# A change to a kernel

A Trainium2 kernel in Tile. Each change is traced through the code before it is run; then its result is given, and at the end why.

## The reference

~~~python
import numpy as np
def setup_inputs():
    num_nodes, in_features, out_features = 4096, 64, 64
    num_edges = 50000
    n_heads = 4
    return {
        "x": np.random.randn(num_nodes, in_features).astype(np.float32),
        "edge_index": np.random.randint(0, num_nodes, (2, num_edges)).astype(np.int32),
        "weight": np.random.randn(n_heads, in_features, out_features).astype(np.float32) * 0.02,
        "att_src": np.random.randn(n_heads, out_features).astype(np.float32) * 0.02,
        "att_dst": np.random.randn(n_heads, out_features).astype(np.float32) * 0.02,
    }
def reference(x: np.ndarray, edge_index: np.ndarray, weight: np.ndarray,
              att_src: np.ndarray, att_dst: np.ndarray) -> np.ndarray:
    num_nodes, in_features = x.shape
    n_heads, _, out_features = weight.shape
    x_proj = np.zeros((n_heads, num_nodes, out_features), dtype=np.float32)
    for h in range(n_heads):
        x_proj[h] = x @ weight[h]
    src_nodes = edge_index[0]
    dst_nodes = edge_index[1]
    num_edges = len(src_nodes)
    edge_scores = np.zeros((n_heads, num_edges), dtype=np.float32)
    for h in range(n_heads):
        src_att = np.sum(x_proj[h, src_nodes] * att_src[h], axis=-1)
        dst_att = np.sum(x_proj[h, dst_nodes] * att_dst[h], axis=-1)
        edge_scores[h] = src_att + dst_att
    edge_scores = np.where(edge_scores > 0, edge_scores, 0.2 * edge_scores)
    output = np.zeros((n_heads, num_nodes, out_features), dtype=np.float32)
    for h in range(n_heads):
        for i in range(num_edges):
            dst = dst_nodes[i]
            src = src_nodes[i]
            output[h, dst] += np.exp(edge_scores[h, i]) * x_proj[h, src]
    for h in range(n_heads):
        for dst in range(num_nodes):
            edges_to_dst = np.where(dst_nodes == dst)[0]
            if len(edges_to_dst) > 0:
                total = np.sum(np.exp(edge_scores[h, edges_to_dst]))
                output[h, dst] /= (total + 1e-8)
    return output.transpose(1, 0, 2).reshape(num_nodes, -1).astype(np.float32)
import numpy as _np_drawn
_drawn = setup_inputs
def setup_inputs():
    _np_drawn.random.seed(189195722)
    return _drawn()
~~~

## The kernel

This version passes the check below.

~~~python
import dataclasses
from contextlib import ExitStack
import numpy as np
import concourse.bass as bass
import concourse.tile as tile
from concourse import mybir
from concourse._compat import with_exitstack
from concourse.masks import make_identity
P = 128
ALPHA = 0.2
F32 = mybir.dt.float32
BF16 = mybir.dt.bfloat16
I32 = mybir.dt.int32
OP = mybir.AluOpType
ACTF = mybir.ActivationFunctionType
AX = mybir.AxisListType.X
PSUM = bass.MemoryType.PSUM
L = 512
RUN = 8
NR = P // RUN
RL = RUN * L
W1 = 256
W2 = 128
BD = 125
KPAD = float(1 << 24)
def av(a, off, *dims):
    return dataclasses.replace(a, offset=a.offset + off, ap=[list(a.ap[0])] + [list(d) for d in dims])
@with_exitstack
def kernel_body(ctx: ExitStack, tc: tile.TileContext, x: bass.AP, edge_index: bass.AP,
                         weight: bass.AP, att_src: bass.AP, att_dst: bass.AP, out: bass.AP):
    nc = tc.nc
    V, S, G, T = nc.vector, nc.scalar, nc.gpsimd, nc.tensor
    N, Din = x.shape
    H, _, Dout = weight.shape
    E = edge_index.shape[1]
    NB = N // P
    ND = -(-N // BD)
    NI = -(-ND // 8)
    SG = N // NR
    C = H * Dout
    CW = C + H
    XC = Din + 2 * H
    assert (N, Din, H, Dout) == (4096, 64, 4, 64)
    E0, rem = divmod(E, P)
    EL = E0 + (rem > 0)
    assert EL <= L
    t64 = edge_index.tensor
    ei = dataclasses.replace(t64, shape=[t64.shape[0], t64.shape[1], 2], dtype=I32).ap()
    skey1 = nc.dram_tensor("gat_sorted1", (1, P * L + W1), F32).ap()
    skey2 = nc.dram_tensor("gat_sorted2", (1, P * L + W2), I32).ap()
    bin_dram = nc.dram_tensor("gat_bins", (8 * NI, 2, NR, W2), BF16).ap()
    cst = ctx.enter_context(tc.tile_pool(name="cst", bufs=1))
    order = ExitStack()
    order.enter_context(tc.manual_schedule())
    eS = cst.tile([P, EL, 2], I32)
    eD = cst.tile([P, EL, 2], I32)
    EH = EL // 2
    for e in (slice(0, EH), slice(EH, E0)):
        for t, k, eng in ((eS, 0, nc.sync), (eD, 1, nc.scalar)):
            eng.dma_start(out=t[:, e, :], in_=ei[k, 0:P * E0, :].rearrange("(p e) c -> p e c", p=P)[:, e, :])
    if rem:
        r0 = rem // 32 * 32
        V.memset(eS[r0:P, E0, :], N)
        V.memset(eD[r0:P, E0, :], 0)
        for t, k, eng in ((eS, 0, nc.sync), (eD, 1, nc.scalar)):
            eng.dma_start(out=t[0:rem, E0, :], in_=ei[k, P * E0:E, :])
    pidx = cst.tile([P, 1], I32)
    G.iota(pidx[:], pattern=[[1, 1]], base=0, channel_multiplier=1)
    io = cst.tile([P, P], I32)
    G.iota(io[:], pattern=[[1, P]], base=0, channel_multiplier=0)
    ident = cst.tile([P, P], F32)
    make_identity(nc, ident[:])
    def bits(name, shift, mask):
        i = cst.tile([P, 1], I32, name=f"{name}_i")
        f = cst.tile([P, 1], F32, name=f"{name}_f")
        V.tensor_scalar(out=i[:], in0=pidx[:], scalar1=shift, scalar2=mask, op0=OP.logical_shift_right,
                        op1=OP.bitwise_and)
        G.tensor_copy(out=f[:], in_=i[:])
        return f
    sj = []
    for j in range(3):
        f = bits(f"b{j}", j, 1)
        G.tensor_scalar(out=f[:], in0=f[:], scalar1=-2.0, scalar2=1.0, op0=OP.mult, op1=OP.add)
        sj.append(f)
    sig = cst.tile([P, 1], F32)
    G.tensor_tensor(out=sig[:], in0=sj[0][:], in1=sj[1][:], op=OP.mult)
    G.tensor_tensor(out=sig[:], in0=sig[:], in1=sj[2][:], op=OP.mult)
    ioF = cst.tile([P, P], F32)
    V.tensor_copy(out=ioF[:], in_=io[:])
    nb1 = cst.tile([P, NR + 1], F32)
    V.tensor_scalar(out=nb1[:], in0=ioF[:, 0:NR + 1], scalar1=-float(SG), scalar2=0.5, op0=OP.mult, op1=OP.add)
    p8 = bits("p8", 3, 15)
    p16 = bits("p16", 4, 7)
    pm16 = bits("pm16", 0, 15)
    pm8 = bits("pm8", 0, 7)
    eps = cst.tile([P, H], BF16)
    one = cst.tile([P, P], BF16)
    nil = cst.tile([P, H], BF16)
    G.memset(one[:], 1.0)
    for t in (eps, nil):
        G.memset(t[:], 0.0)
    left = np.float32(1e-8)
    for i in range(3):
        term = left.astype(mybir.dt.np(BF16))
        G.memset(eps[32 * i:32 * i + 1, :], float(term))
        left = left - term.astype(np.float32)
    goff = cst.tile([P, 1], F32)
    G.tensor_scalar(out=goff[:], in0=p8[:], scalar1=-float(SG * N), scalar2=None, op0=OP.mult)
    nb2 = cst.tile([P, ND + 1], F32)
    G.tensor_scalar(out=nb2[:], in0=ioF[:, 0:ND + 1], scalar1=-float(BD * SG), scalar2=-float(N * SG), op0=OP.mult,
                    op1=OP.max)
    G.tensor_scalar(out=nb2[:], in0=nb2[:], scalar1=0.5, scalar2=None, op0=OP.add)
    pF = cst.tile([P, 2], F32)
    G.tensor_copy(out=pF[:, 0:1], in_=pidx[:])
    G.tensor_scalar(out=pF[:, 1:2], in0=pF[:, 0:1], scalar1=float(P), scalar2=None, op0=OP.add)
    off1 = cst.tile([P, 2], F32)
    for i in range(2):
        G.tensor_scalar(out=off1[:, i:i + 1], in0=pm8[:], scalar1=float(RL), scalar2=float(8 * i * RL),
                        op0=OP.mult, op1=OP.add)
    off2 = cst.tile([P, 1], F32)
    G.tensor_scalar(out=off2[:], in0=pm16[:], scalar1=float(RL), scalar2=None, op0=OP.mult)
    boff = cst.tile([P, NI], F32)
    pg = cst.tile([P, 1], F32)
    G.tensor_scalar(out=pg[:], in0=pm16[:], scalar1=-float(N), scalar2=None, op0=OP.mult)
    for i in range(NI):
        G.tensor_scalar(out=boff[:, i:i + 1], in0=p16[:], scalar1=-float(BD), scalar2=-float(8 * i * BD),
                        op0=OP.mult, op1=OP.add)
        G.tensor_tensor(out=boff[:, i:i + 1], in0=boff[:, i:i + 1], in1=pg[:], op=OP.add)
    m16 = cst.tile([P, 16], F32)
    G.tensor_scalar(out=m16[:], in0=ioF[:, 0:16], scalar1=p8[:, 0:1], scalar2=None, op0=OP.is_equal)
    m8 = cst.tile([P, 8], F32)
    G.tensor_scalar(out=m8[:], in0=ioF[:, 0:8], scalar1=p16[:, 0:1], scalar2=None, op0=OP.is_equal)
    sel1 = cst.tile([P, 2, P], F32)
    for i in range(2):
        G.tensor_scalar(out=sel1[:, i, :], in0=av(ioF[:], 8 * i, [0, 16], [1, 8]), scalar1=p8[:, 0:1], scalar2=None,
                        op0=OP.is_equal)
    sel2 = cst.tile([P, P], F32)
    G.tensor_scalar(out=sel2[:], in0=av(ioF[:], 0, [0, 8], [1, 16]), scalar1=p8[:, 0:1], scalar2=None,
                    op0=OP.is_equal)
    pad = cst.tile([1, W1], F32)
    G.memset(pad[:], KPAD)
    nc.gpsimd.dma_start(out=skey1[0:1, P * L:P * L + W1], in_=pad[:])
    padi = cst.tile([1, W2], I32)
    G.tensor_copy(out=padi[:], in_=pad[:, 0:W2])
    nc.gpsimd.dma_start(out=skey2[0:1, P * L:P * L + W2], in_=padi[:])
    identb = cst.tile([P, P], BF16)
    xa = cst.tile([P, NB, XC], BF16)
    AB = P + 2 * H
    adb = cst.tile([P, ND, AB], BF16)
    Wbd = cst.tile([P, 2, P], F32)
    ws1 = cst.tile([P, 2], F32)
    we1 = cst.tile([P, 2], F32)
    ws2 = cst.tile([P, NI], F32)
    we2 = cst.tile([P, NI], F32)
    most = cst.tile([1, 2], I32)
    class Sorter:
        def __init__(self, pool, first):
            self.a = [first, pool.tile([P, L], F32, name="sA"), pool.tile([P, L], F32, name="sB")]
            self.cur = 0
            self.y = pool.tile([P, L], F32, name="sY")
            self.z = pool.tile([P, L], F32, name="sZ")
        def step(self):
            s = self.a[self.cur]
            self.cur = 2 if self.cur == 1 else 1
            return s, self.a[self.cur]
        def flip(self, k, width=L):
            s, d = self.step()
            h = 1 << (k - 1)
            n = width >> k
            V.tensor_tensor(out=av(d[:], 0, [2 * h, n], [1, h]), in0=av(s[:], 0, [2 * h, n], [1, h]),
                            in1=av(s[:], 2 * h - 1, [2 * h, n], [-1, h]), op=OP.min)
            V.tensor_tensor(out=av(d[:], h, [2 * h, n], [1, h]), in0=av(s[:], h, [2 * h, n], [1, h]),
                            in1=av(s[:], h - 1, [2 * h, n], [-1, h]), op=OP.max)
        def half(self, j, width=L, to=None):
            s, d = self.step()
            d = to or d
            h = 1 << j
            n = width >> (j + 1)
            for o, op in ((0, OP.min), (h, OP.max)):
                V.tensor_tensor(out=av(d[:], o, [2 * h, n], [1, h]), in0=av(s[:], 0, [2 * h, n], [1, h]),
                                in1=av(s[:], h, [2 * h, n], [1, h]), op=op)
        def opposed(self, j):
            s, d = self.step()
            h = 1 << j
            n = L >> (j + 1)
            for o, op in ((0, OP.min), (h, OP.max)):
                V.scalar_tensor_tensor(out=av(d[:], o, [2 * h, n], [1, h]), in0=av(s[:], h, [2 * h, n], [1, h]),
                                       scalar=-1.0, in1=av(s[:], 0, [2 * h, n], [1, h]), op0=OP.mult, op1=op)
        def rows(self, first, n=L):
            w8 = -(-n // 8) * 8
            w128 = n // 128 * 128 if n % 128 <= 8 else L
            for k in range(first, 10):
                w = w8 if k <= 3 else w128 if k <= 7 else L
                self.flip(k, w)
                for j in range(k - 2, -1, -1):
                    self.half(j, w if k <= 7 or j > 6 else w128 if j > 2 else w8)
                if k == 3:
                    kept = self.cur
                if k == 7 and first <= 3:
                    assert self.cur == kept
        def turn(self):
            s, d = self.step()
            V.transpose(out=d[:], in_=s[:])
        def runs(self, to=None):
            s, d = self.step()
            V.stream_shuffle(out=self.z[:], in_=s[:], mask=[p ^ 1 for p in range(32)])
            V.tensor_scalar(out=self.y[:], in0=s[:], scalar1=sig[:, 0:1], scalar2=None, op0=OP.mult)
            V.scalar_tensor_tensor(out=d[:], in0=av(self.z[:], L - 1, [-1, L]), scalar=sig[:, 0:1], in1=self.y[:],
                                   op0=OP.mult, op1=OP.min)
            s, d = self.step()
            V.tensor_scalar(out=d[:], in0=s[:], scalar1=sj[0][:, 0:1], scalar2=None, op0=OP.mult)
            for j in range(8, -1, -1):
                self.half(j)
            for m in range(1, 3):
                self.turn()
                self.opposed(m)
                for j in range(m - 1, -1, -1):
                    self.half(j)
                self.turn()
                for j in range(8, -1, -1):
                    self.half(j, to=to if m == 2 and j == 0 else None)
            return to or self.a[self.cur]
    def store(skey, t):
        nc.sync.dma_start(out=skey[0, 0:P * L].rearrange("(p e) -> p e", p=P), in_=t[:])
    def below(pool, v, n, nbnd, nt, room):
        sgn = pool.tile([P, room + 1], F32, name="sgn")
        G.memset(sgn[:, 0:1], float(n))
        junk = pool.tile([P, n], F32, name="junk")
        for b in range(1, nt + 1):
            S.activation(out=junk[:], in_=v, func=ACTF.Sign, bias=nbnd[:, b:b + 1], scale=1.0,
                         accum_out=sgn[:, b:b + 1])
        if room > nt:
            S.copy(out=sgn[:, nt + 1:room + 1], in_=av(sgn[:], nt, [0, room - nt]))
        return sgn
    def bounds(pool, pp, sgn, nt, n, sels, off, mask, nk, ws, we):
        ni = ws.shape[1] // len(sels)
        for i, sel in enumerate(sels):
            ps = pp.tile([P, nt + 1], F32, name=f"cnt_ps{i}")
            T.matmul(out=ps[:], lhsT=sel, rhs=sgn[:], start=True, stop=True)
            cnt = pool.tile([P, nt + 1], F32, name=f"cnt{i}")
            V.tensor_scalar(out=cnt[:], in0=ps[:], scalar1=-0.5, scalar2=RUN * n / 2, op0=OP.mult, op1=OP.add)
            for o, t in ((0, ws), (1, we)):
                pick = pool.tile([P, ni, nk], F32, name=f"pick{i}{o}")
                V.tensor_tensor(out=pick[:], in0=av(cnt[:], o, [nk, ni], [1, nk]),
                                in1=av(mask[:], 0, [0, ni], [1, nk]), op=OP.mult)
                V.tensor_reduce(out=t[:, i * ni:(i + 1) * ni], in_=pick[:], axis=AX, op=OP.add)
                V.tensor_tensor(out=t[:, i * ni:(i + 1) * ni], in0=t[:, i * ni:(i + 1) * ni],
                                in1=av(off[:], i, [0, ni]), op=OP.add)
    def longest(pool, pp, ws, we, k):
        mx = pool.tile([P, ws.shape[1]], F32, name=f"mx{k}")
        V.tensor_tensor(out=mx[:], in0=we[:], in1=ws[:], op=OP.subtract)
        mx1 = pool.tile([P, 1], F32, name=f"mxr{k}")
        V.tensor_reduce(out=mx1[:], in_=mx[:], axis=AX, op=OP.max)
        mx_ps = pp.tile([1, P], F32, name=f"mx_ps{k}")
        T.transpose(out=mx_ps[:], in_=mx1[:], identity=ident[:])
        V.tensor_reduce(out=most[:, k:k + 1], in_=mx_ps[:], axis=AX, op=OP.max)
    def room(k, n):
        return nc.values_load(most[0:1, k:k + 1], min_val=0, max_val=RUN * n,
                              skip_runtime_bounds_check_because="a count of a run's edges")
    def fetch(pool, skey, start, n, to, what):
        w = start.shape[1]
        wi = pool.tile([P, w], I32, name=f"wi{what}")
        V.tensor_copy(out=wi[:], in_=start)
        for i in range(w):
            G.indirect_dma_start(out=to[:, i * n:(i + 1) * n], out_offset=None, in_=skey[:, :],
                                 in_offset=bass.IndirectOffsetOnAxis(ap=wi[:, i:i + 1], axis=1))
    def group(pool, pp, start):
        raw = pool.tile([P, L], F32, name="raw")
        fetch(pool, skey1, start, W1, raw, 1)
        kr = pool.tile([P, L], F32, name="kr")
        S.activation(out=kr[:], in_=raw[:], func=ACTF.Identity, bias=goff[:, 0:1])
        sgn = below(pool, kr[:], L, nb2, ND, 8 * NI)
        so = Sorter(pool, raw)
        so.rows(9)
        ki = pool.tile([P, L], I32, name="ki")
        store(skey2, so.runs(ki))
        bounds(pool, pp, sgn, 8 * NI, L, [sel2[:]], off2, m8, 8, ws2, we2)
    def tables(pr, pps, pp1):
        S.copy(out=identb[:], in_=ident[:])
        xf = pr.tile([P, NB, Din], F32)
        nc.scalar.dma_start(out=xf[:], in_=x.rearrange("(b p) d -> p b d", p=P))
        wS = pr.tile([Din, H, Dout], F32)
        nc.scalar.dma_start(out=wS[:], in_=weight.rearrange("h c o -> c h o"))
        attbd = pr.tile([P, 2, 4], F32)
        G.memset(attbd[:], 0.0)
        for h in range(H):
            for k, a in enumerate((att_src, att_dst)):
                nc.gpsimd.dma_start(out=attbd[(h % 2) * 64:(h % 2) * 64 + 64, h // 2, 2 * k + h % 2:2 * k + h % 2 + 1],
                                    in_=a[h:h + 1, :].rearrange("a o -> o a"))
        G.memset(Wbd[:], 0.0)
        for h in range(H):
            hh = h % 2
            nc.gpsimd.dma_start(out=Wbd[hh * 64:hh * 64 + 64, h // 2, hh * 64:hh * 64 + 64], in_=weight[h, :, :])
        uv = pr.tile([Din, 2, H], F32)
        for i in range(2):
            ps = pps.tile([P, Din], F32, tag="pp")
            T.transpose(out=ps[:], in_=wS[:, 2 * i:2 * i + 2, :], identity=ident[0:Din, 0:Din])
            wT = pr.tile([P, Din], F32, name=f"wT{i}")
            S.copy(out=wT[:], in_=ps[:])
            ps2 = pps.tile([Din, 4], F32, tag="pp")
            T.matmul(out=ps2[:], lhsT=wT[:], rhs=attbd[:, i, :], start=True, stop=True)
            S.copy(out=uv[:, :, 2 * i:2 * i + 2], in_=av(ps2[:], 0, [2, 2], [1, 2]))
        S.copy(out=xa[:, :, 2 * H:XC], in_=xf[:])
        xT = pr.tile([Din, ND * BD + P - BD], F32)
        G.memset(xT[:, N:], 0.0)
        for q in range(NB // 4):
            ps = pps.tile([Din, 4, P], F32, tag="pp")
            for i in range(4):
                T.transpose(out=ps[:, i, :], in_=xf[:, 4 * q + i, :], identity=ident[:])
            S.copy(out=xT[:, 4 * q * P:4 * (q + 1) * P], in_=ps[:])
        for k, (n, step, to) in enumerate(((NB, P, xa[:, :, 0:2 * H]), (ND, BD, adb[:, :, P:AB]))):
            ps = pp1.tile([P, n, H], F32, name=f"at_ps{k}")
            for b in range(n):
                T.matmul(out=ps[:, b, :], lhsT=xT[:, b * step:b * step + P], rhs=uv[:, k, :], start=(b == 0), stop=True,
                         skip_group_check=True)
            S.copy(out=to[:, :, 0:H], in_=ps[:])
            S.mul(out=to[:, :, H:2 * H], in_=ps[:], mul=ALPHA)
        S.copy(out=adb[:, :, 0:P], in_=av(identb[:], 0, [0, ND], [1, P]))
    NT = NR
    AW = 2 * BD + H
    class Windows:
        def __init__(self, pool, start):
            self.win = pool.tile([P, NI, W2], I32, name="win")
            self.t = pool.tile([P, NI, 2, W2], I32, name="t")
            self.tb = pool.tile([P, NI, 2, W2], BF16, name="tb")
            fetch(pool, skey2, start, W2, self.win[:].rearrange("p i e -> p (i e)"), 2)
        def unpack(self, i, *engs):
            t, tb = self.t[:, i], self.tb[:, i]
            V.tensor_scalar(out=t[:, 1, :], in0=self.win[:, i, :], scalar1=SG - 1, scalar2=None, op0=OP.bitwise_and)
            V.tensor_scalar(out=t[:, 0, :], in0=self.win[:, i, :], scalar1=8, scalar2=None,
                            op0=OP.logical_shift_right)
            (S.copy if i == 0 else V.tensor_copy)(out=tb[:, 1, :], in_=t[:, 1, :])
            V.tensor_scalar(out=tb[:, 0, :], in0=t[:, 0, :], scalar1=boff[:, i:i + 1], scalar2=None, op0=OP.add)
            for k, eng in enumerate(engs):
                eng.dma_start(out=dataclasses.replace(bin_dram[8 * i, k], ap=[[2 * NR * W2, 8], [W2, NR], [1, W2]]),
                              in_=self.tb[:, i, k, :])
    CH = ((0, 6), (6, 6), (12, 4))
    S0 = P + 2 * H
    XW = 208
    PW = 256
    class Blocks:
        def __init__(self, ctx, sink):
            pool = lambda **kw: ctx.enter_context(tc.tile_pool(**kw))
            self.bcp = pool(name="bc", bufs=4)
            self.bp = pool(name="blk", bufs=2)
            self.psx = pool(name="ps_x", bufs=2, space=PSUM)
            self.psa = pool(name="ps_a", bufs=1, space=PSUM)
            self.sink = sink
            self.bc, self.oh, self.ex, self.xs, self.wv, self.val = ({} for _ in range(6))
        def load(self, b):
            if b < ND:
                t = self.bcp.tile([P, 2, NT * W2], BF16, name="bc")
                nc.sync.dma_start(out=t[:], in_=dataclasses.replace(bin_dram[b], ap=[[0, P], [NT * W2, 2],
                                                                                    [1, NT * W2]]))
                self.bc[b] = t
        def spread(self, b, tb):
            bc = self.bc[b] = self.bcp.tile([P, 2, NT * W2], BF16, name="bc")
            for c, (t0, n) in enumerate(CH):
                ps = self.psx.tile([P, CH[0][1], PW], F32, name="ps")
                for i in range(n):
                    T.matmul(out=ps[:, i, :], lhsT=av(identb[:], b * NT + t0 + i, [0, P]), rhs=tb, start=(i % 2 == 0),
                             stop=True, skip_group_check=True)
                (S.copy if c < 2 else V.tensor_copy)(out=av(bc[:], t0 * W2, [W2, n], [NT * W2, 2], [1, W2]),
                                                     in_=av(ps[:], 0, [PW, n], [W2, 2], [1, W2]))
                if c == 1:
                    self.onehot(b, *CH[0])
            for c in (1, 2):
                self.onehot(b, *CH[c])
        def onehot(self, b, t0=0, nt=NT, halves=(0, 1)):
            if b >= ND:
                return
            if t0 == 0 and halves[0] == 0:
                self.oh[b] = self.bp.tile([P, 3, NT * W2], BF16, name="oh")
            oh, bc = self.oh[b], self.bc[b]
            e = slice(t0 * W2, (t0 + nt) * W2)
            for i in halves:
                if i == 0:
                    V.tensor_scalar(out=oh[:, 0:2, e], in0=bc[:, :, e], scalar1=pF[:, 0:1], scalar2=None,
                                    op0=OP.is_equal)
                else:
                    V.tensor_scalar(out=oh[:, 2, e], in0=bc[:, 1, e], scalar1=pF[:, 1:2], scalar2=None,
                                    op0=OP.is_equal)
        def gather(self, b, c):
            if b >= ND:
                return
            oh = self.oh[b]
            if c == 0:
                self.ex[b] = self.bp.tile([P, 2, H, NT, 2], BF16, name="ex")
                self.xs[b] = self.bp.tile([P, NT, XW], BF16, name="xs")
            ex, xs = self.ex[b], self.xs[b]
            t0, n = CH[c]
            ps = self.psx.tile([P, CH[0][1], PW], F32, name="ps")
            for i in range(n):
                t = t0 + i
                e = slice(t * W2, (t + 1) * W2)
                T.matmul(out=ps[:, i, P:P + XC], lhsT=oh[:, 1, e], rhs=xa[:, 2 * t, :], start=(i % 2 == 0), stop=False,
                         skip_group_check=True)
                T.matmul(out=ps[:, i, 0:S0], lhsT=oh[:, 0, e], rhs=adb[:, b, :], start=False, stop=False,
                         skip_group_check=True)
            for i in range(n):
                t = t0 + i
                T.matmul(out=ps[:, i, P:P + XC], lhsT=oh[:, 2, t * W2:(t + 1) * W2], rhs=xa[:, 2 * t + 1, :],
                         start=False, stop=True, skip_group_check=True)
            S.activation(out=av(ex[:], 2 * t0, [2, n], [2 * NT, 2 * H], [1, 2]),
                         in_=av(ps[:], P, [PW, n], [1, 2 * H], [0, 2]), func=ACTF.Exp)
            S.copy(out=xs[:, t0:t0 + n, 0:P + XC], in_=ps[:, 0:n, 0:P + XC])
            if c == len(CH) - 1:
                self.oh.pop(b), self.bc.pop(b)
        def weights(self, b):
            if b >= ND:
                return
            ex = self.ex.pop(b)
            wv = self.bp.tile([P, H, NT, 2], BF16, name="wv")
            V.tensor_tensor(out=wv[:], in0=ex[:, 0], in1=ex[:, 1], op=OP.max)
            self.wv[b] = wv
        def values(self, b, parts=1):
            xs, wv = self.xs[b], self.wv[b]
            val = self.bp.tile([P, NT, C], BF16, name="val")
            n = H // parts
            for h in range(0, H, n):
                V.tensor_tensor(out=av(val[:], h * Dout, [Dout, n], [C, NT], [1, Din]),
                                in0=av(xs[:], S0, [0, n], [XW, NT], [1, Din]),
                                in1=av(wv[:], h * 2 * NT, [2, n * NT], [0, Din // 2], [1, 2]), op=OP.mult)
            self.val[b] = val
        def sums(self, b, k):
            xs = self.xs[b]
            if k < 0:
                self.acc = self.psa.tile([P, AW], F32, name="acc")
                wv = self.wv.pop(b)
                T.matmul(out=self.acc[:, 2 * BD:AW], lhsT=one[:], rhs=self.sink.first[:], start=True, stop=False,
                         skip_group_check=True)
                for t in range(NT):
                    T.matmul(out=self.acc[:, 2 * BD:AW], lhsT=xs[:, t, 0:P],
                             rhs=av(wv[:], 2 * t, [2 * NT, H]), start=False, stop=(t == NT - 1), skip_group_check=True)
                return
            val = self.val[b]
            for t in range(NT):
                T.matmul(out=self.acc[:, k * BD:(k + 1) * BD], lhsT=val[:, t, k * P:(k + 1) * P],
                         rhs=xs[:, t, 0:BD], start=False, stop=(t == NT - 1), skip_group_check=True)
            if k == 1:
                self.val.pop(b), self.xs.pop(b)
                self.sink.take(b, self.acc[:])
        def run(self, also={}):
            for c in range(len(CH)):
                self.gather(0, c)
            self.onehot(1)
            self.weights(0)
            for b in range(ND):
                self.load(b + 4)
                self.values(b, 2 if b == ND - 1 else 1)
                self.gather(b + 1, 0)
                if b:
                    self.sink.project(b - 1)
                self.sums(b, -1)
                self.gather(b + 1, 1)
                self.gather(b + 1, 2)
                pair = b and b % 2 == 0
                if pair:
                    self.sink.invert(2)
                self.onehot(b + 2, halves=(0,))
                self.weights(b + 1)
                self.onehot(b + 2, halves=(1,))
                if pair:
                    self.sink.give(b - 2, 2)
                self.sums(b, 0)
                self.sums(b, 1)
                if b in also:
                    also[b]()
            self.sink.project(ND - 1)
            n = 2 - ND % 2
            self.sink.invert(n)
            self.sink.give(ND - n, n)
    class Finish:
        def __init__(self, ctx):
            self.first = eps
            self.fp = ctx.enter_context(tc.tile_pool(name="fin", bufs=2))
            self.psf = ctx.enter_context(tc.tile_pool(name="ps_f", bufs=1, space=PSUM))
        def take(self, b, acc):
            if b % 2 == 0:
                self.aT = self.fp.tile([P, 2, AW], F32, name="aT")
                self.pf = self.psf.tile([P, 2, C], F32, name="pf")
            S.copy(out=self.aT[:, b % 2, :], in_=acc)
        def project(self, b):
            for k in range(2):
                T.matmul(out=self.pf[:, b % 2, k * P:(k + 1) * P], lhsT=self.aT[:, b % 2, k * BD:k * BD + P],
                         rhs=Wbd[:, k, :], start=(b % 2 == 0 and k == 0), stop=True, skip_group_check=True)
        def invert(self, n):
            self.inv = self.fp.tile([P, 2, H], F32, name="inv")
            V.reciprocal(out=self.inv[0:BD, 0:n], in_=self.aT[0:BD, 0:n, 2 * BD:AW])
        def give(self, b, n):
            res = self.fp.tile([P, 2, H, Dout], F32, name="res")
            V.tensor_tensor(out=res[0:BD, 0:n], in0=av(self.pf[0:BD], 0, [Dout, n * H], [1, Dout]),
                            in1=av(self.inv[0:BD], 0, [1, n * H], [0, Dout]), op=OP.mult)
            for i in range(n):
                m = min(BD, N - (b + i) * BD)
                nc.sync.dma_start(out=out[(b + i) * BD:(b + i) * BD + m, :],
                                  in_=res[0:m, i].rearrange("p h o -> p (h o)"))
    class Total:
        def __init__(self, total):
            self.first = nil
            self.total = total
        def take(self, b, acc):
            V.tensor_tensor(out=self.total[:, b, :], in0=acc, in1=self.total[:, b, :], op=OP.add)
        def project(self, b):
            pass
        def invert(self, n):
            pass
        def give(self, b, n):
            pass
    def advance(pool, ws, we, w, what):
        n = ws.shape[1]
        at = pool.tile([P, n], F32, name=f"at{what}")
        gone = pool.tile([P, n], F32, name=f"gone{what}")
        V.tensor_tensor(out=gone[:], in0=ws[:], in1=we[:], op=OP.is_ge)
        V.tensor_scalar(out=at[:], in0=ws[:], scalar1=-1.0, scalar2=float(P * L), op0=OP.mult, op1=OP.add)
        V.tensor_tensor(out=at[:], in0=at[:], in1=gone[:], op=OP.mult)
        V.tensor_tensor(out=at[:], in0=at[:], in1=ws[:], op=OP.add)
        V.tensor_scalar(out=ws[:], in0=ws[:], scalar1=float(w), scalar2=None, op0=OP.add)
        return at
    with tc.tile_pool(name="sort1", bufs=1) as so1, tc.tile_pool(name="pre", bufs=1) as pr, \
            tc.tile_pool(name="pps", bufs=2, space=PSUM) as pps, \
            tc.tile_pool(name="pp1", bufs=1, space=PSUM) as pp1:
        sli = so1.tile([P, EL], I32)
        tF = so1.tile([P, EL], F32)
        uF = so1.tile([P, EL], F32)
        key = so1.tile([P, L], F32)
        so = Sorter(so1, key)
        for t in (key, so.a[2]):
            V.memset(t[:, EL:L], KPAD)
        sgn = below(so1, av(eS[:], 0, [2, EL]), EL, nb1, NR, NR)
        for e, n in ((0, EH), (EH, EL - EH)):
            src = av(eS[:], 2 * e, [2, n])
            dst = av(eD[:], 2 * e, [2, n])
            c = slice(e, e + n)
            V.tensor_scalar(out=sli[:, c], in0=src, scalar1=SG - 1, scalar2=None, op0=OP.bitwise_and)
            V.tensor_scalar(out=tF[:, c], in0=sli[:, c], scalar1=1.0 - N, scalar2=None, op0=OP.mult)
            V.scalar_tensor_tensor(out=uF[:, c], in0=dst, scalar=float(SG), in1=tF[:, c], op0=OP.mult, op1=OP.add)
            V.scalar_tensor_tensor(out=key[:, c], in0=src, scalar=float(N), in1=uF[:, c], op0=OP.mult, op1=OP.add)
        tables(pr, pps, pp1)
        so.rows(1, EL)
        store(skey1, so.runs())
        bounds(so1, pp1, sgn, NR, EL, [sel1[:, 0, :], sel1[:, 1, :]], off1, m16, NR, ws1, we1)
    with tc.tile_pool(name="sort2", bufs=1) as so2, tc.tile_pool(name="pp2", bufs=1, space=PSUM) as pp2:
        group(so2, pp2, ws1[:])
        win = Windows(cst, ws2[:])
        longest(so2, pp2, ws1, we1, 0)
        longest(so2, pp2, ws2, we2, 1)
        n1, n2 = room(0, EL), room(1, L)
        warm = pp2.tile([P, L], F32, name="warm")
        for i in range(6):
            T.matmul(out=warm[:], lhsT=identb[:], rhs=adb[:, 0:4, 0:P], start=True, stop=True)
    with ExitStack() as st:
        blocks = Blocks(st, Finish(st))
        win.unpack(0, nc.sync, nc.scalar)
        for b in range(1, 4):
            blocks.load(b)
        for i in range(1, 4):
            win.unpack(i, nc.sync, nc.sync)
        blocks.spread(0, win.tb[:, 0])
        blocks.run({i - 3: lambda i=i: win.unpack(i, nc.sync, nc.sync) for i in range(4, NI)})
    order.close()
    with tc.If((n1 > W1) | (n2 > W2)):
        with tc.tile_pool(name="all", bufs=1) as al:
            total = al.tile([P, ND, AW], F32)
            V.memset(total[:], 0.0)
            with tc.For_i(0, n1, W1):
                at1 = advance(al, ws1, we1, W1, 1)
                with tc.tile_pool(name="sort3", bufs=1) as so3, tc.tile_pool(name="pp3", bufs=1, space=PSUM) as pp3:
                    group(so3, pp3, at1[:])
                    longest(so3, pp3, ws2, we2, 1)
                m2 = room(1, L)
                with tc.For_i(0, m2, W2):
                    with ExitStack() as st:
                        win = Windows(st.enter_context(tc.tile_pool(name="win", bufs=1)), advance(al, ws2, we2, W2, 2)[:])
                        for i in range(NI):
                            win.unpack(i, nc.sync, nc.scalar)
                        blocks = Blocks(st, Total(total))
                        for b in range(4):
                            blocks.load(b)
                        blocks.onehot(0)
                        blocks.run()
            with ExitStack() as st:
                V.tensor_scalar(out=total[:, :, 2 * BD:AW], in0=total[:, :, 2 * BD:AW], scalar1=1e-8, scalar2=None,
                                op0=OP.add)
                fin = Finish(st)
                for b in range(ND):
                    fin.take(b, total[:, b, :])
                    fin.project(b)
                    if b % 2 or b == ND - 1:
                        fin.invert(b % 2 + 1)
                        fin.give(b - b % 2, b % 2 + 1)
_INS = ['x', 'edge_index', 'weight', 'att_src', 'att_dst']
_OUTS = [((4096, 256), 'float32')]
def kernel(**inputs):
    import numpy as _np
    import concourse.bacc as _bacc
    import concourse.tile as _tile
    from concourse import mybir as _mybir
    from concourse.bass_utils import run_bass_kernel_spmd as _run
    nc = _bacc.Bacc("TRN2", target_bir_lowering=False, num_devices=1)
    arrays, args = {}, []
    for name in _INS:
        a = _np.ascontiguousarray(inputs[name])
        if a.dtype.kind in "iu":
            a = a.astype(_np.int64)
        arrays[f"in_{name}_dram"] = a
        args.append(nc.dram_tensor(f"in_{name}_dram", a.shape, _mybir.dt.from_np(a.dtype), kind="ExternalInput").ap())
    for i, (shape, dtype) in enumerate(_OUTS):
        dt = _mybir.dt.from_np(_np.dtype(dtype))
        args.append(nc.dram_tensor(f"out_{i}_dram", shape, dt, kind="ExternalOutput").ap())
    with _tile.TileContext(nc) as tc:
        kernel_body(tc, *args)
    r = _run(nc, [arrays], core_ids=[0])
    got = tuple(r.results[0][f"out_{i}_dram"] for i in range(len(_OUTS)))
    return got[0]
~~~

## The check

Each version is built for the chip and then run in the instruction-level simulator with its race detector on. The run must end, and the outputs must be finite and agree with the reference within bounds. A version can fail by a data race, a semaphore race, a deadlock, NaN or inf, wrong values, a read of memory that it has not written, or a refusal by the build. The simulator fills memory that was never written with NaN and refuses most reads of bytes that still belong to an earlier tile. Tile gives a tile its slot at its first write; tiles of one tag take their slots in the order in which the code first writes them, while other ready work may be reordered; a deadlock over slots is found when the kernel is built.

## Change 1, to the kernel above

~~~diff
--- before.py
+++ after.py
@@ -424,22 +424,31 @@
             self.val[b] = val
         def sums(self, b, k):
             xs = self.xs[b]
+            apart = b == ND - 1 and self.sink.apart
             if k < 0:
                 self.acc = self.psa.tile([P, AW], F32, name="acc")
+                self.to = [self.acc[:, i * BD:(i + 1) * BD] for i in range(2)]
+                if apart:
+                    self.to = [self.psx.tile([P, CH[0][1], PW], F32, name="ps")[:, 0, 0:BD] for i in range(2)]
                 wv = self.wv.pop(b)
                 T.matmul(out=self.acc[:, 2 * BD:AW], lhsT=one[:], rhs=self.sink.first[:], start=True, stop=False,
                          skip_group_check=True)
                 for t in range(NT):
                     T.matmul(out=self.acc[:, 2 * BD:AW], lhsT=xs[:, t, 0:P],
                              rhs=av(wv[:], 2 * t, [2 * NT, H]), start=False, stop=(t == NT - 1), skip_group_check=True)
+                if apart:
+                    self.sink.take(b, self.acc[:, 2 * BD:AW], 2 * BD)
                 return
             val = self.val[b]
             for t in range(NT):
-                T.matmul(out=self.acc[:, k * BD:(k + 1) * BD], lhsT=val[:, t, k * P:(k + 1) * P],
-                         rhs=xs[:, t, 0:BD], start=False, stop=(t == NT - 1), skip_group_check=True)
+                T.matmul(out=self.to[k], lhsT=val[:, t, k * P:(k + 1) * P], rhs=xs[:, t, 0:BD],
+                         start=apart and t == 0, stop=(t == NT - 1), skip_group_check=True)
+            if apart:
+                self.sink.take(b, self.to[k], k * BD)
+            elif k == 1:
+                self.sink.take(b, self.acc[:])
             if k == 1:
                 self.val.pop(b), self.xs.pop(b)
-                self.sink.take(b, self.acc[:])
         def run(self, also={}):
             for c in range(len(CH)):
                 self.gather(0, c)
@@ -469,17 +478,18 @@
             self.sink.project(ND - 1)
             n = 2 - ND % 2
             self.sink.invert(n)
-            self.sink.give(ND - n, n)
+            self.sink.give(ND - n, n, 2)
     class Finish:
         def __init__(self, ctx):
             self.first = eps
+            self.apart = True
             self.fp = ctx.enter_context(tc.tile_pool(name="fin", bufs=2))
             self.psf = ctx.enter_context(tc.tile_pool(name="ps_f", bufs=1, space=PSUM))
-        def take(self, b, acc):
-            if b % 2 == 0:
+        def take(self, b, acc, at=0):
+            if b % 2 == 0 and acc.shape[-1] != BD:
                 self.aT = self.fp.tile([P, 2, AW], F32, name="aT")
                 self.pf = self.psf.tile([P, 2, C], F32, name="pf")
-            S.copy(out=self.aT[:, b % 2, :], in_=acc)
+            S.copy(out=self.aT[:, b % 2, at:at + acc.shape[-1]], in_=acc)
         def project(self, b):
             for k in range(2):
                 T.matmul(out=self.pf[:, b % 2, k * P:(k + 1) * P], lhsT=self.aT[:, b % 2, k * BD:k * BD + P],
@@ -487,17 +497,21 @@
         def invert(self, n):
             self.inv = self.fp.tile([P, 2, H], F32, name="inv")
             V.reciprocal(out=self.inv[0:BD, 0:n], in_=self.aT[0:BD, 0:n, 2 * BD:AW])
-        def give(self, b, n):
+        def give(self, b, n, parts=1):
             res = self.fp.tile([P, 2, H, Dout], F32, name="res")
-            V.tensor_tensor(out=res[0:BD, 0:n], in0=av(self.pf[0:BD], 0, [Dout, n * H], [1, Dout]),
-                            in1=av(self.inv[0:BD], 0, [1, n * H], [0, Dout]), op=OP.mult)
-            for i in range(n):
-                m = min(BD, N - (b + i) * BD)
-                nc.sync.dma_start(out=out[(b + i) * BD:(b + i) * BD + m, :],
-                                  in_=res[0:m, i].rearrange("p h o -> p (h o)"))
+            nh = H // parts
+            for k, eng in zip(range(parts), (nc.sync, nc.scalar)):
+                h = slice(k * nh, (k + 1) * nh)
+                V.tensor_tensor(out=res[0:BD, 0:n, h], in0=av(self.pf[0:BD], k * nh * Dout, [C, n], [Dout, nh], [1, Dout]),
+                                in1=av(self.inv[0:BD], k * nh, [H, n], [1, nh], [0, Dout]), op=OP.mult)
+                for i in range(n):
+                    m = min(BD, N - (b + i) * BD)
+                    eng.dma_start(out=out[(b + i) * BD:(b + i) * BD + m, k * nh * Dout:(k + 1) * nh * Dout],
+                                  in_=res[0:m, i, h].rearrange("p h o -> p (h o)"))
     class Total:
         def __init__(self, total):
             self.first = nil
+            self.apart = False
             self.total = total
         def take(self, b, acc):
             V.tensor_tensor(out=self.total[:, b, :], in0=acc, in1=self.total[:, b, :], op=OP.add)
@@ -505,7 +519,7 @@
             pass
         def invert(self, n):
             pass
-        def give(self, b, n):
+        def give(self, b, n, parts=1):
             pass
     def advance(pool, ws, we, w, what):
         n = ws.shape[1]
~~~

### Trace

1. The diff, hunk by hunk.
 - `sums`: new flag `apart`, new list `self.to`, two `psx` tiles of tag `ps` for the last block, `take` called after each of three groups, `start=apart and t == 0`.
 - `run`: the last `give` gets `parts=2`.
 - `Finish`: `apart = True`; `take` gets `at`, and makes `aT` (pool `fin`, bufs 2) and `pf` (pool `ps_f`, bufs 1) when b is even and the width is not `BD`.
 - `give`: the product and the stores are split over heads, on `nc.sync` and `nc.scalar`.
 - `Total`: `apart = False`, and `give` accepts `parts`.

2. Constants. `ND = -(-4096 // 125)` = 33, so the last block is b = 32, which is even. `NI` = 5, `AW` = 254, H = 4. The flag is true only in `Finish` at b = 32; blocks 0 to 31 use `self.acc` as before.

3. Do the new `ps` tiles fit in PSUM? A `ps` tile is 6 × 256 × 4 = 6144 bytes, three banks; two slots make six. `acc` takes 1016 bytes, one bank, and `pf` takes 2 × 256 × 4 = 2048 bytes, one bank. The sum is eight banks, unchanged. The last earlier users of tag `ps` are the gathers of block 32, made in trip b = 31, and their readers `S.activation` and `S.copy` come earlier in the code. At b = 32, `gather(33, c)` returns at once, so no third tile contends. The slots are free once those ScalarE reads end, and Tile orders that.

4. Are the flags right in these tiles? For k = 0, t = 0 the matmul has `start=True` into columns 0 to 124 of the first tile's first bank; t = 1 to 15 accumulate. For k = 1 the same happens in the second tile, in another bank. The Trainium skill's PSUM page says that such a first matmul clears the bits of its whole bank on the written quadrants; neither bank holds another open group. In `acc` the count group starts with `start=True` on `one` and `first` and stops at t = 15. For b < 32, `start` is False and columns 0 to 249 find their bits cleared by that same start, as before. This holds.

5. Do the three copies cover `aT` for block 32? Widths 4, 125 and 125 go to columns 250:254, 0:125 and 125:250. `project(32)` with k = 0 reads 0:128, and with k = 1 reads 125:253. All 254 columns of index 0 are written by then. Operand kinds are legal: ScalarE reads fp32 PSUM and writes fp32 SBUF.

6. When is the new `aT` made? Before the change `take(b)` was called from `sums(b, 1)`, at the end of a trip. Now, for b = 32, `self.sink.take(b, self.acc[:, 2 * BD:AW], 2 * BD)` is called within `sums(32, -1)`. The width is 4, not 125, and 32 is even, so both `self.aT` and `self.pf` are rebound there.

7. Trip by trip through `run`.
 - b = 2, a first pair trip: `project(1)` uses the `aT` made at `take(0)`; `sums(2, -1)` takes nothing; `invert(2)` reads indices 0 and 1 of that `aT`, written for blocks 0 and 1; `give(0, 2)` reads the `pf` written by `project(0)` and `project(1)`; `sums(2, 1)` then makes the next pair of tiles. Correct.
 - b = 16, a middle trip: the same order, with blocks 14 and 15. Correct.
 - b = 32: `project(31)` still reads the old `aT` and writes index 1 of the old `pf`. Then `sums(32, -1)` rebinds both names. `pair = b and b % 2 == 0` is true, so `invert(2)` and `give(30, 2)` follow under the new names.

8. Who writes the bytes that `invert(2)` reads at b = 32? It reads `self.aT[0:BD, 0:n, 2 * BD:AW]` with n = 2, that is indices 0 and 1, columns 250:254. Index 0 was just written from block 32's denominators. Index 1 of this tile is written by nobody: `take` writes `b % 2` = 0, and block 33 does not exist. The new tile takes the slot of the `aT` of blocks 28 and 29, so those bytes still hold an earlier tile's data. The simulator refuses such a read.

9. Could reordering put it right? The names are bound in Python while the code is traced, so the operand of `V.reciprocal` is the new tile whatever the schedule does. The block also runs inside `tc.manual_schedule()`. No schedule turns this read into one of the blocks 30 and 31 tile.

10. What does `give(30, 2)` read? `in0=av(self.pf[0:BD], 0, [C, 2], [Dout, 4], [1, Dout])` now names the new `pf`, whose first write is `project(32)` after the loop. At this point it has no writer at all. The projections of blocks 30 and 31 sit in the old `pf` and are never read. This is the second read of unwritten bytes, and rows 3750 to 3999 of the output could not be right in any case.

11. Is the split in `give` sound otherwise? For the last call n = 1, `nh` = 2: k = 0 covers heads 0 and 1, k = 1 covers heads 2 and 3. `in0` offsets are 0 and 128, `in1` offsets 0 and 2, output columns 0:128 and 128:256, and m = min(125, 96) = 96. The two halves are disjoint in `res` and in DRAM. For parts = 1 and n = 2, the pattern [256, 2], [64, 4], [1, 64] names the same elements as the old [64, 8], [1, 64]. At most one tensor input is from PSUM, so that rule holds.

12. Is the fallback touched? `Total` has `apart` False, so `take(b, self.acc[:])` is called once with two arguments, and `give(..., 2)` is accepted. `fin.take(b, total[:, b, :])` has width 254 and makes its tiles on each even b. Those orders are unchanged.

13. Weighing. The bank split, the flags, the coverage of `aT` and the split stores close. The early rebinding in `sums(32, -1)` does not: it is certain on every schedule and lies in the main path. The first consumer is `V.reciprocal` in `invert(2)`, reading index 1 of an `aT` in which it was never written; `give(30, 2)` then reads a `pf` with no writer. Wrong values would be the consequence if reads were unguarded, but the refused read is met first. A complaint at build time over the writerless `pf` remains a smaller possibility of the same fault. The forecast is a read of unwritten or foreign memory.

Verdict before the run: it reads memory that it has not written, or goes out of bounds (chance of passing: 2 in 100).

### Result

The version read memory that it had not written, or went out of bounds.

~~~text
RuntimeError: Attempt to read data for sbuf tensor aT_4949 (id: 341) accessed memory that's potentially conflicting with
  - aT_4559 (line 490, id: 322)
~~~

## Trying a fix

Step 8 found this fault: `aT_4949` is block 32's tile and `aT_4559`, made at line 490, the earlier tile on its bytes. Steps 6, 7 and 10 give the rebinding. The repair must bind both tiles after `give(30, 2)`, so the count copy moves into `sums(32, 0)`.

~~~diff
--- before.py
+++ after.py
@@ -437,8 +437,8 @@
                     T.matmul(out=self.acc[:, 2 * BD:AW], lhsT=xs[:, t, 0:P],
                              rhs=av(wv[:], 2 * t, [2 * NT, H]), start=False, stop=(t == NT - 1), skip_group_check=True)
-                if apart:
-                    self.sink.take(b, self.acc[:, 2 * BD:AW], 2 * BD)
                 return
             val = self.val[b]
+            if apart and k == 0:
+                self.sink.take(b, self.acc[:, 2 * BD:AW], 2 * BD)
             for t in range(NT):
                 T.matmul(out=self.to[k], lhsT=val[:, t, k * P:(k + 1) * P], rhs=xs[:, t, 0:BD],
~~~

`invert(2)` and `give(30, 2)` now see the tiles of blocks 30 and 31; only then does the width-4 copy bind new ones. The three copies still cover columns 0 to 253 before `project(32)`. The count copy reads `acc` while products go to other PSUM banks, and the eight-bank total stays. The remaining risk is a fault hidden in the two late `ps` tiles or the split stores; their slots and patterns close when counted, so a pass is expected. Chance of passing: 91 in 100.

The patched version passed the check.

The run confirms that binding the new tiles after `give(30, 2)` removes the refused read; no chip run was made. This cures the fault: the copy of the counts is only traced later in the trip, still ahead of the product matmuls, and the separate banks and split stores stay. Those were not tested alone. "The repair must bind both tiles after `give(30, 2)`" is too strong: keeping the old pair under its own names would also do.

## Why change 1 failed

The deciding rule is that the simulator refuses most reads of bytes that still belong to an earlier tile, this one by `V.reciprocal` included. It comes from the check's statement and its message; the wrong name comes from the code. Before change 1, `take` came at the end of `sums(b, 1)`, after `invert` and `give`. A chip would be harmed (not run): blocks 30 and 31 would be divided by the denominators of block 32 and of an older block.

The trace in hindsight. The forecast was right. Step 8 decided it, resting on steps 6 and 7. Step 10's second fault, the new `pf` read by `give(30, 2)` before `project(32)`, was not reached in the first run; the patched version does not have it, since the tiles are now bound after that call. The patched version keeps the separate banks, the flags, the three copies and the split stores of steps 3, 4, 5 and 11, so its pass supports those together, for the simulator only. The recounts (33 blocks, eight banks, rows 3750 to 3999, m = 96) hold.

To carry over. When part of a block's result is taken earlier and that call also rebinds an attribute naming the current tile, list each later use of the attribute in the same trip and check which pair it is meant for, above all in the last block.
